# A change to a kernel

A Trainium2 kernel in raw Bass. Each change is traced through the code before it is run; then its result is given, and at the end why.

## The inputs

From the reference program:

~~~python
D_MODEL = 1024
BATCH = 1
SEQ = 128
DEPTH = 2
DEC_BATCH = 1
DEC_SEQ = 128
PAST_LEN = 128
GRID_W = 64
N_EVEN = (DEPTH + 1) // 2
N_ODD = DEPTH // 2
EPS = 1e-6
SSD_HEADS = 16
SSD_HEAD_DIM = 64
D_SSD = SSD_HEADS * SSD_HEAD_DIM
SSD_GROUPS = 2
SSD_STATE = 128
SSD_CONV = 5
SSD_CHUNK = 128
CONV_DIM = D_SSD + 2 * SSD_GROUPS * SSD_STATE
ATT_HEADS = 16
ATT_KV_HEADS = 4
ATT_REP = ATT_HEADS // ATT_KV_HEADS
ATT_HEAD_DIM = 64
D_ATT = ATT_HEADS * ATT_HEAD_DIM
ATT_KV_DIM = ATT_KV_HEADS * ATT_HEAD_DIM
WINDOW = 128
ATT_BLOCK = 128
ATT_SCALE = ATT_HEAD_DIM ** -0.5
ROPE_BASE = 10000.0
GLA_HEADS = 4
GLA_DK = D_MODEL // 2
GLA_DV = D_MODEL
GLA_HEAD_K = GLA_DK // GLA_HEADS
GLA_HEAD_V = GLA_DV // GLA_HEADS
GLA_LOWRANK = 16
GLA_GATE_NORM = 16.0
GLA_CHUNK = 64
N_EXPERT_GROUPS = 4
EXPERTS_PER_GROUP = 4
N_EXPERTS = N_EXPERT_GROUPS * EXPERTS_PER_GROUP
TOP_K = 2
D_EXPERT = 512
D_IN_EVEN = D_SSD + CONV_DIM + 2 * SSD_HEADS + D_ATT + 2 * ATT_KV_DIM
~~~

The reference program's inputs, by name, type and shape:

~~~text
x_prompt: float32 [1, 128, 1024]
x_sample: float32 [1, 128, 1024]
cache_k_attn: float32 [1, 1, 128, 4, 64]
cache_v_attn: float32 [1, 1, 128, 4, 64]
state_ssd_fwd: float32 [1, 1, 16, 64, 128]
state_ssd_bwd: float32 [1, 1, 16, 64, 128]
state_gla_fwd: float32 [1, 1, 4, 128, 256]
state_gla_bwd: float32 [1, 1, 4, 128, 256]
c: float32 [1, 1024]
c_ctx: float32 [1024]
w_ada: float32 [2, 1024, 6144]
b_ada: float32 [2, 6144]
norm_mix_w: float32 [2, 1024]
norm_ffn_w: float32 [2, 1024]
w_in_even: float32 [1, 1024, 4128]
conv_w: float32 [1, 5, 1536]
conv_b: float32 [1, 1536]
dt_bias_fwd: float32 [1, 16]
dt_bias_bwd: float32 [1, 16]
a_log_fwd: float32 [1, 16]
a_log_bwd: float32 [1, 16]
d_skip: float32 [1, 16]
ssd_norm_w: float32 [1, 1024]
attn_sink: float32 [1, 16]
w_out_even: float32 [1, 2048, 1024]
w_in_odd: float32 [1, 1024, 3104]
w_gk2_fwd: float32 [1, 16, 512]
b_gk_fwd: float32 [1, 512]
w_gk2_bwd: float32 [1, 16, 512]
b_gk_bwd: float32 [1, 512]
gla_norm_w: float32 [1, 256]
w_out_odd: float32 [1, 1024, 1024]
w_router_group: float32 [2, 1024, 4]
b_router_group: float32 [2, 4]
w_router_expert: float32 [2, 1024, 16]
b_router_expert: float32 [2, 16]
w_gate_exp: float32 [2, 16, 1024, 512]
w_up_exp: float32 [2, 16, 1024, 512]
w_down_exp: float32 [2, 16, 512, 1024]
final_norm_w: float32 [1024]
~~~

## The kernel

This version passes the check below. Parts that the changes do not touch are left out, as marked.

~~~python
from contextlib import ExitStack
import numpy as np
import concourse.bass as bass
from concourse import mybir
F32 = mybir.dt.float32
ACT = mybir.ActivationFunctionType
ALU = mybir.AluOpType
AX = mybir.AxisListType
P = 128
D = 1024
KT = D // P
T = 256
NS = 2
# ... lines 14 to 21 left out
GH, GK, GV, CH = 4, 128, 256, 64
# ... lines 23 to 34 left out
CONVW, CONVB, SSDN, GLAN, FINN, CVEC, CCTX = 128, 188, 200, 208, 210, 218, 226
(IDENT, ONES, MEAN_D, MEAN_V, LE, GE, GT, LT, BLE, BGE, BGT, BLT, COS, SIN, ROT, IOTA) = range(16)
NCONST = 17
# ... lines 38 to 66 left out
MX, NEGM, RSUM, SNKD, SNKE, RINV = 0, 16, 32, 48, 64, 80
(LG, GMAX, OHG, GEX, EPR, EL, EMX, OH1, P2, M2, OH2, DEN, GPR, LOC, CMB, VAL, VMX, SEL, RK, CNT) = \
    (0, 40, 48, 56, 64, 96, 104, 120, 128, 136, 144, 152, 156, 160, 192, 224, 232, 256, 288, 320)
def build(nc, A, O):
    with ExitStack() as ctx:
# ... lines 72 to 74 left out
        def S(name):
            if name not in sems:
                sems[name] = ctx.enter_context(nc.semaphore(name))
            return sems[name]
        ring = sb("ring", [P, RING, CHUNK])
        cst = sb("cst", [P, NCONST, P])
# ... lines 81 to 83 left out
        feat = sb("feat", [P, 2 * P])
        csilu = sb("csilu", [P, KT, NS])
        mods = sb("mods", [P, 2, 48, NS])
        rstd = sb("rstd", [P, GH, T])
# ... lines 88 to 108 left out
        tiny = sb("tiny", [P, 1024])
        need = ctx.enter_context(nc.sbuf_tensor("need", [P, 2], mybir.dt.int32))
        pref = sb("pref", [P, 4])
        eps = sb("eps", [P, 1])
        ps = ctx.enter_context(nc.psum_tensor("ps", [P, 8, 512], F32))
# ... lines 114 to 116 left out
        def W(i):
            return wide[:, i, :]
# ... lines 119 to 145 left out
        IN = ([1024 + 256 * i for i in range(6)] + [3616, 3872] + [2592 + 256 * i for i in range(4)]
              + [256 * i for i in range(4)],
              [256 * i for i in range(12)])
        n_ada = 6 * D // 256
        n_first = 2 * D // 256
# ... lines 151 to 159 left out
        for name, n in (("in0", len(IN[0])), ("out0", n_out[0]), ("moe0", NE * PER_EXPERT), ("in1", len(IN[1])), ("out1", n_out[1]), ("moe1", NE * PER_EXPERT)):
# ... lines 161 to 168 left out
            def step(ins):
                count[0] += 1
                ins.then_inc(S(name), 1)
                eng.wait_ge(S(name), count[0])
# ... lines 173 to 175 left out
        def mm(pe, out, lhsT, rhs, first, last, shared=False):
# ... lines 177 to 179 left out
        def _(sp):
            def load(n, src, k, rounds=0):
                sp.dma_start(slot(n, k), src).then_inc(S(f"landed{n % RING}"), 16)
            def wait_free(n, rounds=0):
                sp.wait_ge(S("slot_used"), rounds * RING + (n + 1 - RING))
            def ada(l, c):
                if l == 0:
                    n, rounds = c, 0
                else:
                    n, (rounds, c) = n_ada + c[1], (c[0], c[0] * per_pair + c[1])
                if l or n >= 3:
                    sp.wait_ge(S("mac_summed"), rounds * per_pair + (n - 2))
                src = A["w_ada"][l].rearrange("(k p) n -> p k n", p=P)[:, :, bass.ds(c * 256, 256)]
                sp.dma_start(a_slots[l][n % 3].rearrange("p (k n) -> p k n", k=KT), src).then_inc(S(f"ada_landed{n % 3}"), 16)
            def w_in_load(l, j):
                n = pos[f"in{l}"] + j
                if n >= RING:
                    wait_free(n)
# ... lines 198 to 207 stand in the diff
                        w_in_load(1, j)
                for j in range(n_out[l]):
                    wait_free(pos[f"out{l}"] + j)
                    load(pos[f"out{l}"] + j, w_out[l][256 * j:256 * j + 256, :].rearrange("(k p) n -> p k n", p=P), 2)
                base = pos[f"moe{l}"]
                wgu = [A[w][l].rearrange("e (k p) f -> p e k f", p=P) for w in ("w_gate_exp", "w_up_exp")]
                wd = A["w_down_exp"][l].rearrange("e (j k p) d -> p e j k d", p=P, k=2)
# ... lines 215 to 222 left out
                with sp.Fori(0, PAIRS) as i:
                    for n, (a, c) in enumerate(PAIR_ORDER):
                        if l == 0 and n in (2, 4, 6):
                            ada(1, (i, n // 2 - 1))
# ... lines 227 to 248 left out
        def _(pool):
            def load(dst, src):
                pool.dma_start(dst, src).then_inc(S("small_in"), 16)
            def spread(src, n):
                return src.rearrange("(a n) -> a n", a=1).broadcast_to([P, n])
            pool.memset(xpf, 0.0).then_inc(S("pad_zero"), 1)
            load(wdt[:, :, :], w_in[0][:, 2560:2592].rearrange("(k p) n -> p k n", p=P))
            load(dtb[:, 0:16], spread(A["dt_bias_fwd"][0], 16))
            load(dtb[:, 16:32], spread(A["dt_bias_bwd"][0], 16))
            load(alog[:, 0:16], spread(A["a_log_fwd"][0], 16))
            load(alog[:, 16:32], spread(A["a_log_bwd"][0], 16))
            load(dskb[:, :], spread(A["d_skip"][0], 16))
            load(sink[:, :], spread(A["attn_sink"][0], 16))
            for l in range(2):
                load(wr[:, l, :, 0:4], A["w_router_group"][l].rearrange("(k p) n -> p k n", p=P))
                load(wr[:, l, :, 4:20], A["w_router_expert"][l].rearrange("(k p) n -> p k n", p=P))
                load(br[:, l, 0:4], spread(A["b_router_group"][l], 4))
                load(br[:, l, 4:20], spread(A["b_router_expert"][l], 16))
            load(ckv[:, 0, :], A["cache_k_attn"][0, 0].rearrange("t h d -> t (h d)"))
            load(ckv[:, 1, :], A["cache_v_attn"][0, 0].rearrange("t h d -> t (h d)"))
            load(wlr[:, :, :], w_in[1][:, 3072:3104].rearrange("(k p) n -> p k n", p=P))
            load(wg[0:16, 0, :], A["w_gk2_fwd"][0])
            load(wg[0:16, 1, :], A["w_gk2_bwd"][0])
            load(wg[16:17, 0, :], A["b_gk_fwd"])
            load(wg[16:17, 1, :], A["b_gk_bwd"])
            pool.wait_ge(S("proj_free"), 8)
            pool.wait_ge(S("small_in"), SMALL)
            for n, keys in enumerate((kv[:, 0, 0:256], kv[:, 1, 0:256], ckv[:, 0, :])):
                pool.tensor_copy(W(5)[:, n * 512:(n + 1) * 512].rearrange("p (j a d) -> p j a d", j=KVH, a=2),
                                 keys.rearrange("p (j d) -> p j d", j=KVH)[:, :, None, :].broadcast_to([P, KVH, 2, 64])).then_inc(S("keys_twice"), 1)
# ... lines 279 to 281 left out
            pool.wait_ge(S("consts_in"), 16)
            for n in range(4):
# ... lines 284 to 286 left out
                pool.tensor_tensor(heads(U), C(GE if n % 2 else LE)[:, None, :].broadcast_to([P, HEADS, P]),
                                   tiny[:, a0:a0 + 16][:, :, None].broadcast_to([P, HEADS, P]),
                                   ALU.mult).then_inc(S("U_ready"), 1)
        @block.tensor
        def _(pe):
            def used(ins):
# ... lines 293 to 299 stand in the diff
            pe.wait_ge(S("x_in"), 32)
            for g in range(4):
# ... lines 302 to 304 left out
            def ada(bank, col, sums, n, rounds=0):
                direct = range(dve_tiles(n), KT)
                if direct:
                    w = a_slots[0][n % 3].rearrange("p (k n) -> p k n", k=KT)
                    pe.wait_ge(S(f"ada_landed{n % 3}"), 16 * (n // 3 + 1))
                for m in range(2):
                    for k in direct:
                        mm(pe, ps[:, bank, col + 2 * m:col + 2 * m + 2], w[:, k, m * P:(m + 1) * P], csilu[:, k, :], k == direct[0], False, shared=True)
                    if m == 0:
                        pe.wait_ge(S("mac"), summed(n, rounds))
                    for g in range(NS):
                        last = mm(pe, ps[:, bank, col + 2 * m + g:col + 2 * m + g + 1], sums[:, g, m * P:(m + 1) * P], cst[:, ONES, 0:1], not direct, True, shared=True)
                last.then_inc(S("mac_summed"), 1)
            def ada0(n):
                ada(0, ADA + 4 * n, a_sums[0][:, n % 4], n)
# ... lines 320 to 337 left out
            def projections(l):
                done = 0 if l == 0 else len(IN[0])
                for j in range(len(IN[l])):
# ... lines 341 to 345 left out
                    if l == 0 and j >= 2:
                        ada0(n_first + j - 2)
                if l == 0:
                    for n in (n_ada - 2, n_ada - 1):
                        ada0(n)
            def out_project(l, src):
                for c in range(n_out[l]):
                    n = pos[f"out{l}"] + c
                    wait_landed(pe, n)
                    for k in range(2):
                        t = 2 * c + k
                        if l:
                            pe.wait_ge(S("gyn"), t + 1)
                        for m in range(KT):
                            last = mm(pe, ps[:, 4 + m // 2, (m % 2) * T:(m % 2 + 1) * T], slot(n, 2)[:, k, m * P:(m + 1) * P],
                                      src(t), t == 0 and m % 2 == 0, t == 2 * n_out[l] - 1, shared=True)
                    used(last)
            def even():
# ... lines 364 to 390 left out
                for s in range(NS):
# ... lines 392 to 422 left out
                    def y_terms(h):
                        terms = [(W(4)[:, d * D + h * HP:d * D + (h + 1) * HP], W(d)[:, h * P:(h + 1) * P]) for d in range(2)]
                        if s:
                            terms += [(hTf[:, d * D + h * HP:d * D + (h + 1) * HP], W(2 + d)[:, h * P:(h + 1) * P]) for d in range(2)]
# ... lines 427 to 454 left out
                for g in range(3):
                    if g:
                        pe.wait_ge(S("yatt"), g + 1)
                    nh = 8 if g else 16
                    for i in range(nh):
                        h = 8 * (g - 1) + i if g else i
                        b, j = 64 * (h % 2), (h // 4) * P
                        i = place(i, nh)
                        if g == 0:
                            last = mm(pe, ps[:, i // 4, (i % 4) * P:(i % 4 + 1) * P], qT[b:b + 64, h // 2, tk(0)], KTC[b:b + 64, j:j + P], True, True)
                        else:
# ... lines 466 to 478 stand in the diff
                                h = 8 * (g - 1) + i if g else i
                                v0 = (h // 4) * 64
                                out = ps[64 * (h % 2):64 * (h % 2) + 64, (i // 8) if g == 0 else 0, (h // 2 % 4) * P:(h // 2 % 4 + 1) * P]
                                q = place(i, nh) * (2 if g else 1) + n
                                v = ckv[:, 1, v0:v0 + 64] if g and n == 0 else kv[:, min(g, 1), 256 + v0:320 + v0]
                                last = mm(pe, out, v, W(1)[:, q * P:(q + 1) * P], n == 0, n == 1 or g == 0)
                    last.then_inc(S("att_raw"), 1)
                pe.wait_ge(S("yatt"), 4)
                out_project(0, lambda t: zs[:, t, :] if t < KT else yatt[:, t - KT, :])
            def odd():
# ... lines 489 to 500 left out
                pe.wait_ge(S("lr"), 1)
                for c in range(4):
# ... lines 503 to 510 stand in the diff
                for c in range(4):
                    mm(pe, ps[:, 4 + c, :], C(BLT if c % 2 else BGT), W(0)[:, c * 512:(c + 1) * 512], True, True).then_inc(S("rest_raw"), 1)
# ... lines 513 to 521 left out
                for n, (s, d, ch) in enumerate(COMBOS):
# ... lines 523 to 531 left out
                for s in range(NS):
                    for h in range(GH):
                        for v in range(2):
# ... lines 535 to 537 left out
                            for d in range(2):
                                for ch in range(2):
                                    q = W(3)[:, (2 * s + d) * 512 + h * P + CH * ch:(2 * s + d) * 512 + h * P + CH * ch + CH]
                                    so = d * D + h * GV + v * P
# ... lines 542 to 548 left out
                            for n, (a, q, c0, w) in enumerate(terms):
                                last = mm(pe, ps[:, b, o + c0:o + c0 + w], a, q, n == 0, n == len(terms) - 1, shared=True)
                    last.then_inc(S("gy_raw"), 1)
                pe.wait_ge(S("gsq"), 1)
# ... lines 553 to 559 stand in the diff
                    for k in range(KT):
                        wait_h(2 * l + 1, k)
                        last = mm(pe, ps[:, 0, T + 32 * s:T + 32 * s + 20], hT[:, k, tk(s)], wr[:, l, k, :], k == 0, k == KT - 1)
                last.then_inc(S("logits"), 1)
                pe.wait_ge(S("zeroed"), 1)
                for b in range(8):
                    mm(pe, ps[:, 4 + b // 2, (b % 2) * T:(b % 2 + 1) * T], C(IDENT), zero, b % 2 == 0, True, shared=True)
# ... lines 567 to 580 left out
                for q in range(4):
                    pe.wait_ge(S("htok"), 4 * l + q + 1)
                    for i in range(4 * q, 4 * q + 4):
                        last = turn(ps[:, q, (i % 4) * P:(i % 4 + 1) * P], DISW[:, (i % 2) * D + (i // 2) * P:(i % 2) * D + (i // 2 + 1) * P])
# ... lines 585 to 587 left out
                def gate_or_up(bank, xs, n0, wait, mark):
                    na = len(xs)
                    for c in range(2):
                        for a in range(na):
                            wait(n0 + c * na + a)
                        for k in range(4):
                            for a, x in enumerate(xs):
# ... lines 595 to 657 left out
                with pe.If(most > CAP):
                    pe.sem_inc(S(f"o{l}_used"), PER_EXPERT)
                    with pe.Fori(0, NE) as e:
                        with pe.Fori(1, T // CAP) as r:
# ... lines 662 to 672 left out
                            for s in range(NS):
                                last = mm(pe, ps[0:CAP, 1, tk(s)], O_DISW[:, s * CAP:(s + 1) * CAP], C(IDENT), True, True)
# ... lines 675 to 679 left out
                            for f in range(FT):
                                last = mm(pe, ps[:, 1, f * CAP:(f + 1) * CAP], O_ACT[:, f * P:(f + 1) * P], cst[0:CAP, IDENT, 0:CAP], True, True)
# ... lines 682 to 685 left out
                            for m in range(KT):
                                last = mm(pe, ps[:, 4 + m // 2, (m % 2) * T:(m % 2 + 1) * T], O_YS[:, m * P:(m + 1) * P],
# ... lines 688 to 693 stand in the diff
            even()
            norm(1)
# ... lines 696 to 705 left out
                last.then_inc(S("y_turned"), 1)
        @block.scalar
# ... lines 708 to 714 stand in the diff
                            (CONVW, A["conv_w"][0].rearrange("t (r p) -> (t r) p", p=P)),
                            (CONVB, A["conv_b"][0].rearrange("(r p) -> r p", p=P)),
                            (SSDN, A["ssd_norm_w"][0].rearrange("(r p) -> r p", p=P)),
                            (GLAN, A["gla_norm_w"][0].rearrange("(r p) -> r p", p=P)),
                            (FINN, A["final_norm_w"].rearrange("(r p) -> r p", p=P)),
# ... lines 720 to 733 stand in the diff
                for k in range(KT):
                    act.wait_ge(S("x_ready"), KT * i + k + 1 if i else 1)
                    act.activation(hT[:, k, :], xT[:, k, :], ACT.Square).then_inc(S("sq"), 1)
                act.wait_ge(S("eps"), 1)
                act.wait_ge(S("ss"), i + 1)
                act.activation(rstd[:, 0, :], ps[:, 0, 0:T], ACT.Sqrt, bias=eps[:, :]).then_inc(S("rms"), 1)
                if i < 4:
                    l, c = i // 2, 24 * (i % 2)
                    for k in range(KT):
                        act.wait_ge(S("h_scaled"), i * KT + k + 1)
                        for s in range(NS):
                            act.activation(hT[:, k, tk(s)], hT[:, k, tk(s)], ACT.Identity, bias=mods[:, l, c + k, s:s + 1]).then_inc(S("h_ready"), 1)
            def even():
                act.wait_ge(S("dt_abs"), 1)
                act.activation(tiny[:, DTE:DTE + 64], tiny[:, DTT:DTT + 64], ACT.Exp, scale=-1.0).then_inc(S("dt_exp"), 1)
                act.activation(alog[:, :], alog[:, :], ACT.Exp).then_inc(S("dt_exp"), 1)
                act.wait_ge(S("dt_u"), 1)
                act.activation(tiny[:, DTL:DTL + 64], tiny[:, DTU:DTU + 64], ACT.Ln).then_inc(S("dt_ln"), 1)
                for j in range(16):
# ... lines 753 to 757 left out
                    dst, src, f = ((xpad[:, 2 * j:2 * j + 2, :, 2:2 + P], b.rearrange("p (a s t) -> p a s t", a=2, s=NS), ACT.Copy) if j < 6 else
                                   (kv[:, :, (j - 6) * 256:(j - 5) * 256], b2, ACT.Copy) if j < 8 else
                                   (qT[:, 2 * (j - 8):2 * (j - 8) + 2, :], b2, ACT.Copy) if j < 12 else
                                   (zs[:, 2 * (j - 12):2 * (j - 12) + 2, :], b2, ACT.Silu))
                    act.activation(dst, src, f).then_inc(S("proj_free"), 1)
                    if 6 <= j < 12:
                        p = 2 * (j - 6)
                        act.wait_ge(S("conv_done"), p + 2)
                        act.activation(xbc[:, p:p + 2, :], xbc[:, p:p + 2, :], ACT.Silu).then_inc(S("xbc_ready"), 1)
# ... lines 767 to 770 left out
                for g in range(5):
                    act.wait_ge(S("tok_turned"), g + 1)
                    dst = xtok[:, g // 2, (g % 2) * 512:(g % 2 + 1) * 512] if g < 4 else btok[:, :]
                    act.activation(dst, ps[:, 5 + g % 3, 0:512 if g < 4 else 256], ACT.Copy).then_inc(S("tok_copied"), 1)
                for g in range(4):
                    act.wait_ge(S("h0_turned"), g + 1)
                    act.activation(hTf[:, g * 512:(g + 1) * 512], ps[:, 1 + g, :], ACT.Copy).then_inc(S("h0_copied"), 1)
                act.wait_ge(S("te_raw"), 1)
                act.activation(tiny[:, TE:TE + 32], ps[:, 7, 256:288], ACT.Exp).then_inc(S("te_exp"), 1)
                unit = 0
                for s in range(NS):
                    if s:
                        act.wait_ge(S("y_raw"), 1)
                    for d in range(2):
                        for w in range(1 + s):
                            for q in range(4):
                                act.wait_ge(S("seg_raw"), unit + 1)
                                act.activation(W(2 * w + d)[:, q * 512:(q + 1) * 512], ps[:, 1 + unit % 4, :], ACT.Exp).then_inc(S("seg_exp"), 1)
                                unit += 1
                    if s == 0:
                        for q in range(4):
                            act.wait_ge(S("st_raw"), q + 1)
                            act.activation(yaf[:, q * 512:(q + 1) * 512], ps[:, 1 + q, :], ACT.Copy).then_inc(S("st_copied"), 1)
                        act.wait_ge(S("st_copied"), 4)
                        for d in range(2):
                            act.dma_start(O[4 + d][0, 0].rearrange("(i a) q n -> (a q) i n", a=2),
                                          yaf[:, d * D:(d + 1) * D].rearrange("p (i n) -> p i n", i=8)).then_inc(S("ssd_stored"), 16)
# ... lines 798 to 800 left out
                act.activation(rstd[:, 1, :], ps[:, 0, 0:T], ACT.Sqrt, bias=eps[:, :]).then_inc(S("yrms"), 1)
                for n, dst in enumerate((KTC, KTL, KTP)):
                    act.wait_ge(S("keys_turned"), n + 1)
                    act.activation(dst, ps[:, 1 + n, :], ACT.Copy).then_inc(S("keys_copied"), 1)
                for g in range(3):
                    nh, w = (8, 256) if g else (16, 128)
                    act.wait_ge(S("negm"), g + 1)
# ... lines 808 to 823 stand in the diff
                        for b in range(2):
                            act.activation(yatt[:, 4 * b:4 * b + 4, tk(0)], ps[:, b, :].rearrange("p (a t) -> p a t", a=4), ACT.Copy).then_inc(S("yatt"), 1)
                    else:
                        act.activation(yatt[:, 4 * (g - 1):4 * g, tk(1)], ps[:, 0, :].rearrange("p (a t) -> p a t", a=4), ACT.Copy).then_inc(S("yatt"), 1)
            def odd():
                for d, name in enumerate(("state_gla_fwd", "state_gla_bwd")):
                    load(W(5)[:, d * D:(d + 1) * D].rearrange("p (h v) -> p h v", h=GH),
                         A[name][0, 0].rearrange("h k v -> k h v"), "s0_in")
                act.wait_ge(S("lr_raw"), 1)
                act.wait_ge(S("lr_ones"), 1)
                act.activation(lr[0:LOWRANK, :], ps[0:16, 0, :], ACT.Copy).then_inc(S("lr"), 1)
                for j in range(12):
                    act.wait_ge(S("slot_used"), pos["in1"] + j + 1)
                    b2 = ps[:, 1 + j % 4, :].rearrange("p (a t) -> p a t", a=2)
                    dst, f = ((qT[:, 2 * j:2 * j + 2, :], ACT.Copy) if j < 2 else
                              (kv[:, :, (j - 2) * 256:(j - 1) * 256], ACT.Copy) if j < 4 else
# ... lines 840 to 849 stand in the diff
                    act.activation(W(1)[:, c * 512:(c + 1) * 512], ps[:, c, :], ACT.Exp).then_inc(S("ecs"), 1)
                    act.activation(W(2)[:, c * 512:(c + 1) * 512], ps[:, c, :], ACT.Exp, scale=-1.0).then_inc(S("ecs"), 1)
                act.wait_ge(S("rest_raw"), 4)
                for c in range(4):
                    act.activation(W(0)[:, c * 512:(c + 1) * 512], ps[:, 4 + c, :], ACT.Exp).then_inc(S("kde"), 1)
                act.wait_ge(S("state"), 4)
                for d in range(2):
                    act.dma_start(O[6 + d][0, 0].rearrange("h k v -> k h v"),
# ... lines 858 to 865 stand in the diff
                act.wait_ge(S("e_sub"), l + 1)
                act.activation(tiny[:, EL:EL + 8], tiny[:, EL:EL + 8], ACT.Exp).then_inc(S("e_exp"), 1)
                for g in range(4):
                    act.wait_ge(S("htok_raw"), 4 * l + g + 1)
                    act.activation(xtok[:, g // 2, (g % 2) * 512:(g % 2 + 1) * 512], ps[:, g, :], ACT.Copy).then_inc(S("htok"), 1)
                for q in range(4):
                    act.wait_ge(S("ct_raw"), 4 * l + q + 1)
                    act.activation(W(0)[:, q * 512:(q + 1) * 512], ps[:, q, :], ACT.Copy).then_inc(S("ct"), 1)
                base = pos[f"moe{l}"]
                def hg(n):
                    act.wait_ge(S("gathered"), n)
                    act.activation(W(1)[:, 0:512], ps[:, 0, :], ACT.Copy).then_inc(S("hg"), 1)
                def ys(i):
                    act.wait_ge(S("slot_used"), i * (2 * PER_EXPERT) + (base + 12))
                    act.activation(YS[:, 0:512], ps[:, 0, :], ACT.Copy).then_inc(S("ys"), 1)
                def pair(i, first=False, final=False):
# ... lines 882 to 885 left out
                    act.activation(SIL, ps[:, 2, :], ACT.Silu).then_inc(S("sil"), 1)
# ... lines 887 to 889 left out
                    act.activation(HT, ps[:, 2, :].rearrange("p (f c) -> p f c", f=FT), ACT.Copy).then_inc(S("ht"), 1)
# ... lines 891 to 898 left out
                with act.If(most > CAP):
                    with act.Fori(1, NE * (T // CAP - 1) + 1) as it:
                        act.wait_ge(S(f"o{l}_used"), it * PER_EXPERT + 2)
                        act.activation(O_SIL, ps[0:CAP, 2, :], ACT.Silu).then_inc(S(f"o{l}_a"), 1)
# ... lines 903 to 911 left out
            for g in range(4):
                act.wait_ge(S("y_turned"), g + 1)
                act.activation(xtok[:, g // 2, (g % 2) * 512:(g % 2 + 1) * 512], ps[:, 1 + g, :], ACT.Copy).then_inc(S("y_tok"), 1)
            act.wait_ge(S("cache_stored"), 32)
        @block.vector
        def _(dve):
# ... lines 918 to 921 left out
            dve.memset(eps[:, :], EPS).then_inc(S("eps"), 1)
# ... lines 923 to 927 left out
            dve.tensor_copy(feat[:, 0:234], ps[:, 0, 0:234]).then_inc(S("feat_ready"), 1)
# ... lines 929 to 935 left out
            def ada(l, n, rounds=0):
                src = a_slots[l][n % 3].rearrange("p (k n) -> p k n", k=KT)
                dve.wait_ge(S(f"ada_landed{n % 3}"), rounds * 16 + 16 * (n // 3 + 1))
                before = (n - 3) if l == 0 else (n - 2)
                if before > 0:
                    dve.wait_ge(S("mac_summed"), rounds * per_pair + before)
                start = summed(n - 1) if n else 0
                for k in range(dve_tiles(n)):
                    for g in range(NS):
                        out = a_sums[l][:, n % 4 if l == 0 else n % 3, g]
                        c = csilu[:, k, g:g + 1]
                        if k:
                            dve.wait_ge(S("mac"), rounds * (per_pair * KT * NS) + (start + 2 * k + g - 1))
                            ins = stt(out, src[:, k, :], c, out, ALU.mult, ALU.add)
                        else:
                            ins = ts(out, src[:, k, :], c, None, ALU.mult)
                        ins.then_inc(S("mac"), 1)
# ... lines 953 to 955 left out
            def ada0_done(n0, n1):
                dve.wait_ge(S("mac_summed"), n1)
                tt(mods[:, 0, 2 * n0:2 * n1], ps[:, 0, ADA + 4 * n0:ADA + 4 * n1].rearrange("p (r s) -> p r s", s=NS),
                   feat[:, BADA + 2 * n0:BADA + 2 * n1][:, :, None].broadcast_to([P, 2 * (n1 - n0), NS]), ALU.add).then_inc(S("mods"), 1)
                dve.wait_ge(S("mods"), 1 if n0 == 0 else 2)
                step(scales(0, *((8, NMIX) if n0 == 0 else (32, NFFN))))
            def norm(i):
                dve.wait_ge(S("rms"), i + 1)
                step(dve.reciprocal(rstd[:, 0, :], rstd[:, 0, :]))
                for k in range(KT):
                    if i == 4:
                        stt(hT[:, k, :], xT[:, k, :], feat[:, FINN + k:FINN + k + 1], rstd[:, 0, :], ALU.mult, ALU.mult).then_inc(S("y_normed"), 1)
# ... lines 968 to 983 left out
            def even():
# ... lines 985 to 997 left out
                stt(t2(DTA, 32), t2(DT, 32), -1.0, alog[:, None, :].broadcast_to([P, NS, 32]), ALU.mult, ALU.mult).then_inc(S("dtA"), 1)
# ... lines 999 to 1059 left out
                step(dve.reciprocal(rstd[:, 1, :], rstd[:, 1, :]))
                for k in range(KT):
                    last = stt(zs[:, k, :], zs[:, k, :], feat[:, SSDN + k:SSDN + k + 1], rstd[:, 1, :], ALU.mult, ALU.mult)
# ... lines 1063 to 1068 left out
                w8 = W(2)[:, 0:D].rearrange("p (k t) -> p k t", k=KT)
                step(tt(w8, ps[:, 5:7, :].rearrange("p b (k t) -> p (b k) t", k=4), C(SIN)[:, None, :].broadcast_to([P, KT, P]), ALU.mult))
                step(tt(q8, qT[:, :, tk(1)], C(COS)[:, None, :].broadcast_to([P, KT, P]), ALU.mult))
                step(tt(q8, q8, w8, ALU.add))
                k4 = KR.rearrange("p (k t) -> p k t", k=4)
                w4 = W(2)[:, D:D + 512].rearrange("p (k t) -> p k t", k=4)
                step(tt(w4, ps[:, 4, :].rearrange("p (k t) -> p k t", k=4), C(SIN)[:, None, :].broadcast_to([P, 4, P]), ALU.mult))
                step(tt(k4, KTL.rearrange("p (k t) -> p k t", k=4), C(COS)[:, None, :].broadcast_to([P, 4, P]), ALU.mult))
                tt(k4, k4, w4, ALU.add).then_inc(S("rope"), 1)
                done = 0
                for g in range(3):
                    nh, w = (8, 256) if g else (16, 128)
# ... lines 1081 to 1083 left out
                    step(dve.tensor_reduce(tiny[:, MX:MX + nh], sc, AX.X, ALU.max))
                    sk = sink[:, h0:h0 + nh].rearrange("p (i a) -> p a i", a=2)
                    def eo(c):
                        return tiny[:, c:c + nh].rearrange("p (a i) -> p a i", a=2)
                    step(stt(eo(MX), eo(MX), SCALE, sk, ALU.mult, ALU.max))
                    step(ts(tiny[:, NEGM:NEGM + nh], tiny[:, MX:MX + nh], -1.0, None, ALU.mult))
                    tt(eo(SNKD), sk, eo(MX), ALU.subtract).then_inc(S("negm"), 1)
                    done += nh + 1
                    dve.wait_ge(S("p_exp"), done)
# ... lines 1093 to 1099 stand in the diff
                step(dve.memset(xpf[:, 0:1024], 0.0))
                for s in range(NS):
                    dve.wait_ge(S("gk_turned"), s + 1)
                    dve.tensor_copy(qT[:, 4:8, tk(s)], ps[:, 5 + s, :].rearrange("p (h t) -> p h t", h=GH)).then_inc(S("gk_copied"), 1)
                for c in range(4):
                    dve.wait_ge(S("gate_raw"), c + 1)
# ... lines 1106 to 1114 stand in the diff
                for c in range(4):
                    dve.wait_ge(S("ecs"), 2 * c + 2)
                    s = c // 2
# ... lines 1118 to 1125 left out
                for s in range(NS):
                    for d in range(2):
                        dve.wait_ge(S("gatt_raw"), 2 * s + d + 1)
                        for ch in range(2):
                            r = slice(CH * ch, CH * ch + CH)
                            src = ps[r, 2 * s + d, :].rearrange("p (h t) -> p h t", h=GH)[:, :, r]
                            step(tt((ATB if d else ATT)[r, s, :, r], src, cst[r, GE if d else LE, r][:, None, :].broadcast_to([CH, GH, CH]), ALU.mult))
# ... lines 1133 to 1139 left out
                for n, (s, d, ch) in enumerate(COMBOS):
# ... lines 1141 to 1144 left out
                    if s == 0 and first:
                        dve.tensor_copy(dst[:, d * D:(d + 1) * D].rearrange("p (b w) -> p b w", b=2), ps[:, b:b + 2, :]).then_inc(S("state"), 1)
                        dve.wait_ge(S("state"), n + 1)
                    else:
                        before = W(5) if s else W(2)
                        for h in range(GH):
                            o = d * D + h * GV
# ... lines 1152 to 1154 left out
                            if h < GH - 1:
                                step(last)
                        last.then_inc(S("state"), 1)
# ... lines 1158 to 1167 stand in the diff
                residual(1, 16, 4)
            def first_of_max(dst, src, mx):
                p4 = pref[:, None, :].broadcast_to([P, NS, 4])
                step(tt(t2(VAL, 4), src, mx.broadcast_to([P, NS, 4]), ALU.is_equal))
                step(tt(t2(VAL, 4), t2(VAL, 4), p4, ALU.mult))
                step(dve.tensor_reduce(tiny[:, VMX:VMX + 2], t2(VAL, 4), AX.X, ALU.max))
                step(tt(dst, t2(VAL, 4), t2(VMX, 1).broadcast_to([P, NS, 4]), ALU.is_equal))
            def moe(l):
# ... lines 1176 to 1178 left out
                step(tt(lg, ps[:, 0, T:T + 64].rearrange("p (s n) -> p s n", s=NS)[:, :, 0:20], br[:, l:l + 1, :].broadcast_to([P, NS, 20]), ALU.add))
                step(dve.tensor_reduce(tiny[:, GMAX:GMAX + 2], lg[:, :, 0:4], AX.X, ALU.max))
                tt(t2(GEX, 4), lg[:, :, 0:4], t2(GMAX, 1).broadcast_to([P, NS, 4]), ALU.subtract).then_inc(S("g_sub"), 1)
                first_of_max(t2(OHG, 4), lg[:, :, 0:4], t2(GMAX, 1))
                for s in range(NS):
                    ep = tiny[:, EPR + 16 * s:EPR + 16 * s + 16]
                    step(tt(ep.rearrange("p (e g) -> p g e", g=4), lg[:, s, 4:20].rearrange("p (g e) -> p g e", g=4),
                            tiny[:, OHG + 4 * s:OHG + 4 * s + 4][:, :, None].broadcast_to([P, 4, 4]), ALU.mult))
                step(dve.tensor_reduce(tiny[:, EL:EL + 8], tiny[:, EPR:EPR + 32].rearrange("p (e g) -> p e g", g=4), AX.X, ALU.add))
                step(dve.tensor_reduce(tiny[:, EMX:EMX + 2], t2(EL, 4), AX.X, ALU.max))
                tt(t2(EL, 4), t2(EL, 4), t2(EMX, 1).broadcast_to([P, NS, 4]), ALU.subtract).then_inc(S("e_sub"), 1)
                dve.wait_ge(S("g_exp"), l + 1)
                step(dve.tensor_reduce(tiny[:, GPR:GPR + 2], t2(GEX, 4), AX.X, ALU.add))
                step(dve.reciprocal(tiny[:, GPR:GPR + 2], tiny[:, GPR:GPR + 2]))
# ... lines 1193 to 1199 left out
                step(dve.reciprocal(tiny[:, DEN:DEN + 2], tiny[:, DEN:DEN + 2]))
# ... lines 1201 to 1203 left out
                step(tt(t2(LOC, 4), t2(LOC, 4), t2(DEN, 1).broadcast_to([P, NS, 4]), ALU.mult))
# ... lines 1205 to 1236 left out
                def pair(i, first=False, final=False):
# ... lines 1238 to 1248 left out
                    if l == 0:
                        n = 2 * per_pair
                        dve.wait_ge(S("mac_summed"), i * per_pair + (n_ada + per_pair))
                        tt(mods[:, 1, bass.ds(i * n, n), :], ps[:, 3, 0:2 * n].rearrange("p (r s) -> p r s", s=NS),
                           feat[:, bass.ds(i * n + (BADA + 48), n)][:, :, None].broadcast_to([P, n, NS]), ALU.add).then_inc(S("mods"), 1)
# ... lines 1254 to 1266 left out
                with dve.If(most > CAP):
                    with dve.Fori(0, NE) as e:
                        with dve.Fori(1, T // CAP) as r:
# ... lines 1270 to 1274 left out
                            tt(dp, iota[:, None, :].broadcast_to([P, NS, CAP]), rk.broadcast_to([P, NS, CAP]), ALU.is_equal).then_inc(S(f"o{l}_d"), 1)
                            dve.wait_ge(S(f"o{l}_d"), it)
                            tt(dw, dp, cw.broadcast_to([P, NS, CAP]), ALU.mult).then_inc(S(f"o{l}_v"), 1)
# ... lines 1278 to 1290 left out
            dve.wait_ge(S("csilu"), 2)
# ... lines 1292 to 1310 left out
def kernel(**inputs):
# ... lines 1312 to 1315 left out
    for name in _INS:
        a = np.ascontiguousarray(inputs[name])
        arrays[f"in_{name}_dram"] = a
        args[name] = nc.dram_tensor(f"in_{name}_dram", a.shape, F32, kind="ExternalInput").ap()
    arrays["in_consts_dram"] = constants()
    args["consts"] = nc.dram_tensor("in_consts_dram", (P, NCONST, P), F32, kind="ExternalInput").ap()
# ... lines 1322 to 1325 left out
~~~

## The check

Each version is built for the chip and then run in the instruction-level simulator with its race detector on. The run must end, and the outputs must be finite and agree with the reference within bounds. A version can fail by a data race, a semaphore race, a deadlock, NaN or inf, wrong values, a read of memory that it has not written, or a refusal by the build. The simulator fills memory that was never written with NaN and refuses most reads of bytes that still belong to an earlier tile.

## Change 1, to the kernel above

~~~diff
--- before.py
+++ after.py
@@ -198,10 +198,13 @@
                 load(n, w_in[l][:, IN[l][j]:IN[l][j] + 256].rearrange("(k p) n -> p k n", p=P), KT)
             for c in range(3):
                 ada(0, c)
-            for c in range(3, n_ada):
-                if c - 3 < len(IN[0]):
-                    w_in_load(0, c - 3)
+            for c in range(3, n_first):
                 ada(0, c)
+            for j in range(len(IN[0])):
+                w_in_load(0, j)
+                if j >= 1 and n_first + j - 1 < n_ada:
+                    ada(0, n_first + j - 1)
+            ada(0, n_ada - 1)
             for l in range(2):
                 if l:
                     for j in range(len(IN[1])):
@@ -293,7 +296,7 @@
                 ins.then_inc(S("slot_used"), 1)
             def turn(out, in_, n=P):
                 return pe.transpose(out, in_, cst[0:n, IDENT, 0:n])
-            pe.wait_ge(S("consts_in"), 16)
+            pe.wait_ge(S("ident_in"), 16)
             pe.wait_ge(S("rows_in"), 160)
             turn(ps[:, 0, 0:P], rows[:, 0, :])
             turn(ps[:, 0, P:P + 106], rows[0:106, 1, :], 106).then_inc(S("rows_turned"), 1)
@@ -466,13 +469,17 @@
                             mm(pe, ps[:, i // 2, (i % 2) * T:(i % 2) * T + P], qT[b:b + 64, h // 2, tk(1)], KTP[b:b + 64, j:j + P], True, True)
                             last = mm(pe, ps[:, i // 2, (i % 2) * T + P:(i % 2) * T + T], QR[b:b + 64, (h // 2) * P:(h // 2 + 1) * P], KR[b:b + 64, j:j + P], True, True)
                     last.then_inc(S("scores"), 1)
-                    pe.wait_ge(S("probs"), g + 1)
                     if g:
-                        pe.wait_ge(S("pT_copied"), 4 * g)
+                        pe.wait_ge(S("pT_low"), 2 * g)
+                        pe.wait_ge(S("pT_high"), 2 * g)
                     for i in range(16):
+                        if i % 8 == 0:
+                            pe.wait_ge(S("probs"), 2 * g + i // 8 + 1)
                         last = turn(ps[:, 4 + i // 4, (i % 4) * P:(i % 4 + 1) * P], W(0)[:, i * P:(i + 1) * P])
-                    last.then_inc(S("probs_turned"), 1)
-                    pe.wait_ge(S("pT_copied"), 4 * (g + 1))
+                        if i % 8 == 7:
+                            last.then_inc(S("probs_turned"), 1)
+                    pe.wait_ge(S("pT_low"), 2 * (g + 1))
+                    pe.wait_ge(S("pT_high"), 2 * (g + 1))
                     for i0 in range(0, nh, 2):
                         for n in range(2 if g else 1):
                             for i in (i0, i0 + 1):
@@ -503,8 +510,8 @@
                     b, d = (5 + c) % 8, c % 2
                     mm(pe, ps[:, b, :], lr[:, d * T + (c // 2) * P:d * T + (c // 2 + 1) * P], wg[:, d, :], True, True).then_inc(S("gate_raw"), 1)
                 pe.wait_ge(S("proj_free"), 28)
-                pe.wait_ge(S("g_ready"), 4)
                 for c in range(4):
+                    pe.wait_ge(S("g_ready"), c + 1)
                     for h in range(GH):
                         last = mm(pe, ps[:, c, h * P:(h + 1) * P], W(0)[:, c * 512 + h * P:c * 512 + (h + 1) * P], C(BGE if c % 2 else BLE), True, True)
                     last.then_inc(S("cs_raw"), 1)
@@ -553,7 +560,8 @@
                 for h in range(GH):
                     for v in range(2):
                         last = mm(pe, ps[:, 4 + h // 2, (h % 2) * T:(h % 2 + 1) * T], C(MEAN_V), W(3)[:, (2 * h + v) * T:(2 * h + v + 1) * T], v == 0, v == 1)
-                last.then_inc(S("gss"), 1)
+                    if h % 2:
+                        last.then_inc(S("gss"), 1)
                 out_project(1, lambda t: yatt[:, t, :])
             def moe(l):
                 for s in range(NS):
@@ -688,6 +696,7 @@
                                           O_CT, False, False, shared=True)
                             last.then_inc(S(f"o{l}_p"), 1)
             pe.wait_ge(S("csilu"), 2)
+            pe.wait_ge(S("consts_in"), 16)
             for n in range(n_first):
                 ada0(n)
             norm(0)
@@ -708,7 +717,6 @@
         def _(act):
             def load(dst, src, name):
                 act.dma_start(dst, src).then_inc(S(name), 16)
-            load(cst[:, :, :], A["consts"], "consts_in")
             for lo, src in ((BADA, A["b_ada"].rearrange("l (r p) -> (l r) p", p=P)),
                             (NMIX, A["norm_mix_w"].rearrange("l (r p) -> (l r) p", p=P)),
                             (NFFN, A["norm_ffn_w"].rearrange("l (r p) -> (l r) p", p=P)),
@@ -720,14 +728,16 @@
                             (CVEC, A["c"][0].rearrange("(r p) -> r p", p=P)),
                             (CCTX, A["c_ctx"].rearrange("(r p) -> r p", p=P))):
                 load(rows[lo % P:lo % P + src.shape[0], lo // P, :], src, "rows_in")
+            load(cst[:, IDENT:IDENT + 1, :], A["consts"][:, IDENT:IDENT + 1, :], "ident_in")
+            load(cst[:, IDENT + 1:, :], A["consts"][:, IDENT + 1:, :], "consts_in")
             load(xtok[:, 0, :], A["x_prompt"][0], "x_in")
             load(xtok[:, 1, :], A["x_sample"][0], "x_in")
+            act.wait_ge(S("feat_ready"), 1)
+            act.activation(csilu[:, :, 0], feat[:, CCTX:CCTX + KT], ACT.Silu).then_inc(S("csilu"), 1)
+            act.activation(csilu[:, :, 1], feat[:, CVEC:CVEC + KT], ACT.Silu).then_inc(S("csilu"), 1)
             for d, name in enumerate(("state_ssd_fwd", "state_ssd_bwd")):
                 load(W(2)[:, d * D:(d + 1) * D].rearrange("p (i n) -> p i n", i=8),
                      A[name][0, 0].rearrange("(i a) q n -> (a q) i n", a=2), "h0_in")
-            act.wait_ge(S("feat_ready"), 1)
-            act.activation(csilu[:, :, 0], feat[:, CCTX:CCTX + KT], ACT.Silu).then_inc(S("csilu"), 1)
-            act.activation(csilu[:, :, 1], feat[:, CVEC:CVEC + KT], ACT.Silu).then_inc(S("csilu"), 1)
             def norm(i):
                 if i == 3:
                     act.wait_ge(S("gla_stored"), 32)
@@ -808,16 +818,16 @@
                     sc = ps[:, 0:4, :].rearrange("p b (h w) -> p (b h) w", w=w)
                     pr = W(0).rearrange("p (h w) -> p h w", w=w)
                     if g:
-                        act.wait_ge(S("probs_turned"), g)
+                        act.wait_ge(S("probs_turned"), 2 * g)
                     for h in range(nh):
                         act.activation(pr[:, h, :], sc[:, h, :], ACT.Exp, scale=SCALE, bias=tiny[:, NEGM + h:NEGM + h + 1],
                                        accum_out=tiny[:, RSUM + h:RSUM + h + 1]).then_inc(S("p_exp"), 1)
                     act.activation(tiny[:, SNKE:SNKE + nh], tiny[:, SNKD:SNKD + nh], ACT.Exp).then_inc(S("p_exp"), 1)
-                    act.wait_ge(S("probs_turned"), g + 1)
+                    act.wait_ge(S("probs_turned"), 2 * g + 1)
                     if g:
                         act.wait_ge(S("att_raw"), g)
-                    for q in range(4):
-                        act.activation(W(1)[:, q * 512:(q + 1) * 512], ps[:, 4 + q, :], ACT.Copy).then_inc(S("pT_copied"), 1)
+                    for q in range(2):
+                        act.activation(W(1)[:, q * 512:(q + 1) * 512], ps[:, 4 + q, :], ACT.Copy).then_inc(S("pT_low"), 1)
                     act.wait_ge(S("att_raw"), g + 1)
                     if g == 0:
                         act.wait_ge(S("ssd_stored"), 32)
@@ -840,10 +850,13 @@
                               (xtok[:, :, (j - 4) * 256:(j - 3) * 256], ACT.Copy) if j < 8 else
                               (zs[:, 2 * (j - 8):2 * (j - 8) + 2, :], ACT.Silu))
                     act.activation(dst, b2, f).then_inc(S("proj_free"), 1)
-                act.wait_ge(S("gate_abs"), 4)
-                act.activation(W(1), W(1), ACT.Exp, scale=-1.0).then_inc(S("gate_exp"), 1)
-                act.wait_ge(S("gate_exp"), 1)
-                act.activation(W(1), W(1), ACT.Ln, bias=1.0).then_inc(S("gate_exp"), 1)
+                halves = [W(1)[:, a * D:(a + 1) * D] for a in range(2)]
+                for a, x in enumerate(halves):
+                    act.wait_ge(S("gate_abs"), 2 * a + 2)
+                    act.activation(x, x, ACT.Exp, scale=-1.0).then_inc(S("gate_exp"), 1)
+                for a, x in enumerate(halves):
+                    act.wait_ge(S("gate_exp"), a + 1)
+                    act.activation(x, x, ACT.Ln, bias=1.0).then_inc(S("gate_ln"), 1)
                 act.wait_ge(S("g_ready"), 4)
                 for c in range(4):
                     act.wait_ge(S("cs_raw"), c + 1)
@@ -858,8 +871,9 @@
                                   hTf[:, d * D:(d + 1) * D].rearrange("p (h v) -> p h v", h=GH)).then_inc(S("gla_stored"), 16)
                 act.wait_ge(S("gy"), 2)
                 act.activation(W(3), yaf, ACT.Square).then_inc(S("gsq"), 1)
-                act.wait_ge(S("gss"), 1)
-                act.activation(rstd[:, :, :].rearrange("p (b h) t -> p b (h t)", b=2), ps[:, 4:6, :], ACT.Sqrt, bias=eps[:, :]).then_inc(S("grms"), 1)
+                for b in range(2):
+                    act.wait_ge(S("gss"), b + 1)
+                    act.activation(rstd[:, 2 * b:2 * b + 2, :].rearrange("p h t -> p (h t)"), ps[:, 4 + b, :], ACT.Sqrt, bias=eps[:, :]).then_inc(S("grms"), 1)
             def moe(l):
                 act.wait_ge(S("g_sub"), l + 1)
                 act.activation(tiny[:, GEX:GEX + 8], tiny[:, GEX:GEX + 8], ACT.Exp).then_inc(S("g_exp"), 1)
@@ -1093,7 +1107,13 @@
                     step(tt(tiny[:, RINV:RINV + nh], tiny[:, RSUM:RSUM + nh], tiny[:, SNKE:SNKE + nh], ALU.add))
                     step(dve.reciprocal(tiny[:, RINV:RINV + nh], tiny[:, RINV:RINV + nh]))
                     pr = W(0).rearrange("p (h w) -> p h w", w=w)
-                    tt(pr, pr, tiny[:, RINV:RINV + nh][:, :, None].broadcast_to([P, nh, w]), ALU.mult).then_inc(S("probs"), 1)
+                    for a in (0, nh // 2):
+                        tt(pr[:, a:a + nh // 2], pr[:, a:a + nh // 2], tiny[:, RINV + a:RINV + a + nh // 2][:, :, None].broadcast_to([P, nh // 2, w]), ALU.mult).then_inc(S("probs"), 1)
+                    dve.wait_ge(S("probs_turned"), 2 * g + 2)
+                    if g:
+                        dve.wait_ge(S("att_raw"), g)
+                    for q in (2, 3):
+                        dve.tensor_copy(W(1)[:, q * 512:(q + 1) * 512], ps[:, 4 + q, :]).then_inc(S("pT_high"), 1)
                 dve.wait_ge(S("slot_used"), pos["out0"] + n_out[0])
                 residual(0, 16, 2)
             def odd():
@@ -1106,9 +1126,9 @@
                     x, y = W(0)[:, c * 512:(c + 1) * 512], W(1)[:, c * 512:(c + 1) * 512]
                     step(dve.tensor_copy(x, ps[:, (5 + c) % 8, :]))
                     stt(y, x, -1.0, x, ALU.mult, ALU.max).then_inc(S("gate_abs"), 1)
-                dve.wait_ge(S("gate_exp"), 2)
                 for c in range(4):
                     x, y = W(0)[:, c * 512:(c + 1) * 512], W(1)[:, c * 512:(c + 1) * 512]
+                    dve.wait_ge(S("gate_ln"), c // 2 + 1)
                     stt(x, x, 0.0, y, ALU.min, ALU.subtract).then_inc(S("g_ready"), 1)
                 dve.wait_ge(S("gk_copied"), 2)
                 dve.wait_ge(S("proj_free"), 16 + 4)
@@ -1158,10 +1178,11 @@
                 for s in range(NS):
                     dve.wait_ge(S("gy_raw"), s + 1)
                     dve.tensor_copy(yatt[:, :, tk(s)], ps[:, 2 * s:2 * s + 2, :].rearrange("p b (k t) -> p (b k) t", k=4)).then_inc(S("gy"), 1)
-                dve.wait_ge(S("grms"), 1)
-                step(dve.reciprocal(rstd[:, :, :], rstd[:, :, :]))
                 dve.wait_ge(S("proj_free"), 28)
                 for i in range(KT):
+                    if i % 2 == 0:
+                        dve.wait_ge(S("grms"), i // 4 + 1)
+                        step(dve.reciprocal(rstd[:, i // 2, :], rstd[:, i // 2, :]))
                     step(stt(yatt[:, i, :], yatt[:, i, :], feat[:, GLAN + i % 2:GLAN + i % 2 + 1], rstd[:, i // 2, :], ALU.mult, ALU.mult))
                     tt(yatt[:, i, :], yatt[:, i, :], zs[:, i, :], ALU.mult).then_inc(S("gyn"), 1)
                 dve.wait_ge(S("slot_used"), pos["out1"] + n_out[1])
~~~

### Trace

1. Hunks in order.
 - SP: the order of layer-0 `ada` and `w_in` loads.
 - PE: the first wait becomes `ident_in`.
 - PE attention: `probs`, `probs_turned` counted in halves; `pT_copied` becomes `pT_low` and `pT_high`.
 - PE odd: `g_ready` waited per c, banks 0-3.
 - PE: `gss` incremented twice, banks 4 and 5.
 - PE: `consts_in` waited before `ada0`.
 - ACT: consts load split in two, after the rows; h0 loads moved after `csilu`.
 - ACT attention: copies q=0,1 only.
 - ACT gate: Exp and Ln in halves of W(1), new `gate_ln`.
 - ACT: `grms` per bank, rstd in two pieces.
 - DVE attention: probabilities in halves, then copies of banks 6,7.
 - DVE gate: `gate_ln` waits.
 - DVE: reciprocal per head under `grms` i//4+1.

2. SP order. n_ada = 24, n_first = 8, 16 `in0` chunks. The first loops load ada 0..7. Then j=0 loads w_in 0; j=1 loads w_in 1 and ada 8; j=8 ada 15; j=15 ada 22; the tail loads ada 23. Each is loaded once, ascending, so the n % 3 slots and `ada_landed` counts hold. Can it hang? Load n waits `mac_summed` >= n-2, which PE's `ada0(n-3)` meets. For n=15 that is `ada0(12)`, called in projection j=6, while SP has already issued w_in up to 8. For n=22, `ada0(19)` is in projection 13, and w_in 15 is out. A ring wait for chunk j asks for chunk j-RING done, and PE gets there with ada up to j-RING+5, which SP issued at index j-RING-2. No cycle. DVE's ada calls are in left-out lines, but load order stays ascending in n.

3. Constants. `turn` reads `cst[0:n, IDENT, 0:n]`, covered by `pe.wait_ge(S("ident_in"), 16)`. ONES is first read in `ada0`, after the new `consts_in` wait; the MEAN matrices come later in PE order. Pool waits `consts_in` 16 itself. The second load covers indices 1..16, so each index has one writer. `rows_in` is still 10 loads = 160. DVE's early lines are left out; its printed C(SIN) and C(COS) reads follow PE results that follow `consts_in`. The h0 load of W(2) only starts later, after `feat_ready`, and still raises `h0_in`.

4. Attention counts. g=0: nh=16, w=128, halves are W(0) columns 0..1023 and 1024..2047; g=1,2: nh=8, w=256, the same columns. PE at i=0 waits `probs` 2g+1 and at i=8 2g+2; turns 0-7 read columns 0..1023 and fill banks 4,5; turns 8-15 fill 6,7. `probs_turned` is 2g+1 after i=7 and 2g+2 after i=15. ACT copies banks 4,5 at 2g+1 while PE writes 6,7: different banks. DVE copies 6,7 at 2g+2. Closed.

5. Attention reuse. Is W(1) overwritten while PE reads it? ACT and DVE both wait `att_raw` g for g>0, and for g=0 the `probs_turned` wait follows all of PE's earlier matmuls, which the Trainium skill's tensor engine page says complete in program order. Is W(0) overwritten early? `act.wait_ge(S("probs_turned"), 2 * g)` precedes the next Exp. PE's value matmuls read all of W(1) after both `pT_low` and `pT_high` reach 2(g+1); the next group's turns wait 2g of each. The score banks 0-3 are rewritten after `yatt`. RINV is rewritten after `probs_turned` 2g+2, which implies both multiplies ended. DVE's last wait needs only PE's turns, so nothing waits in a ring. The DVE copy is fp32 from PSUM to SBUF, which is legal.

6. Gate halves. `gate_abs` 2 and 4 release W(1) columns 0..1023 and 1024..2047. Exp raises `gate_exp` to 1, 2; Ln waits a+1 and raises `gate_ln`; DVE at c=0,1 waits 1 and at c=2,3 waits 2. PE at c waits `g_ready` c+1 and writes bank c. Bank 0 also held the fourth gate product ((5+3) % 8 = 0), but DVE's `step` on that copy ends before any `g_ready`. Banks 1-4 are freed by `proj_free` 28. ACT still waits `g_ready` 4 before overwriting W(1), and `rest_raw` follows all four. Sound.

7. GLA norm, values. h=0,1 write bank 4, then `gss` is 1; h=2,3 write bank 5, then `gss` is 2. ACT b=0 reads bank 4 into rstd heads 0,1; b=1 reads bank 5 into heads 2,3. Each piece is 2 x 256 = 512 columns, so shapes agree. DVE at i=0,2 waits `grms` 1 and takes heads 0,1; at i=4,6 it waits 2 and takes heads 2,3. The reciprocals see the right data.

8. GLA norm, banks afterwards. PE's next act is `out_project(1, ...)`, writing `ps[:, 4 + m // 2, ...]`, banks 4..7. At t=0 its waits are the weights' landing and `gyn` >= 1. What does `gyn` 1 prove? DVE at i=0 waits `grms` >= 1, does the reciprocal of head 0, the stt and the tt, then increments. `grms` 1 is met by ACT's b=0, which read bank 4 only. At t=0, m=2 and m=3 write bank 5, m=2 with the first flag. ACT's b=1 reads `ps[:, 5, :]` and ends with `grms` 2, first waited for at i=4, so only `gyn` 5 carries it.

9. Does anything else order ACT's bank 5 read before t=0? ACT's FIFO order does not help: the increment from b=0 fires when b=0 completes, not when b=1 does. `proj_free` 28 is older. `wait_landed` concerns a weight DMA; no printed wait of SP's on its `out1` loads involves `grms`. `gss` 2 runs from PE to ACT, the wrong way. Before the change a single `grms` increment covered banks 4 and 5, so `gyn` 1 implied both reads were done. The PE write and ACT read of bank 5 for t=0 are now unordered. The Trainium skill's PSUM page says the hardware does not arbitrate two engines on one bank and quadrant; it raises an error and reads can return wrong data. ACT's read may usually finish while DVE does its three operations, but no wait makes it so.

10. Weighing. The SP order, constants, attention halves and gate halves all close on printed waits. The split of `grms` leaves the bank 5 read by ACT's second Sqrt with no path to `out_project(1)` at t=0. That missing order is there on every schedule, so a detector that follows waits should report it ahead of any wrong value. The forecast is a data race on PSUM bank 5 between the scalar and tensor engines.

Verdict before the run: it fails with a data race (chance of passing: 6 in 100).

### Result

The version failed with a data race.

~~~text
PsumBankConflict: PSUM bank conflict (core 0): PE WRITE(ps) and the earlier Activation READ(ps) both use PSUM bank 5, partitions 0-31, and nothing orders them: the earlier instruction is Activation instruction #288 and engine PE is only synchronized with Activation instructions through #287.
Prior Instruction I-3874 : ACT Activation wait:S[gss]>=2 out=[dt.float32@rstd_set+512:[[1024, 128], [1, 512]]] in=[dt.float32@ps_set+2560:[[4096, 128], [1, 512]], dt.float32@eps_set:[[1, 128], [1, 1]], 1, 0] func=ActivationFunctionType.Sqrt  update:S[grms]++1
Current Instruction I-2721 :  PE Matmult out=[dt.float32@ps_set+2560:[[4096, 128], [1, 256]]] in=[dt.float32@yatt_set:[[2048, 128], [1, 256]], dt.float32@ring_set+256:[[12288, 128], [1, 128]]] start_tensor_calc=True stop_tensor_calc=False tile_size=(128, 128) tile_position=(0, 0) 
~~~

## Trying a fix

Step 8 found it. The earlier instruction, ACT's #288, is the b=1 Sqrt reading bank 5 after `gss` 2; PE, synchronized through #287, writes 256 columns there. The repair must order `grms` 2 before that write; a PE wait keeps DVE's per-head start.

~~~diff
--- before.py
+++ after.py
@@ -563,4 +563,5 @@
                     if h % 2:
                         last.then_inc(S("gss"), 1)
+                pe.wait_ge(S("grms"), 2)
                 out_project(1, lambda t: yatt[:, t, :])
             def moe(l):
~~~

`grms` reaches 2 only when both Sqrt reads have completed, so every write of `out_project(1)` to banks 4 and 5 follows them. No cycle arises: ACT's Sqrts need `gss` 1 and 2, which PE raises before this wait, and `eps`. The count is the full total, so no later increment can race it. The split norm, gate and attention stay. The remaining risk is a fault that the first stop hid, in the later expert layers or in the values, which the change barely touches. Chance of passing: 93 in 100.

The patched version passed the check.

The run confirms that the missing order on bank 5 was the fault and that the added wait closes no cycle in the simulator; the patched version was not run on a chip. The patch cures the fault. It gives up the overlap of ACT's second Sqrt with the t=0 products for banks 4, 6 and 7; a wait at t=0 just before m=2 would leave those of bank 4 free.

## Why change 1 failed

The deciding rule is the Trainium skill's PSUM rule: two engines on one bank and quadrant must be ordered by semaphore. A chip does not arbitrate: if the accesses overlap, it raises an error and reads can return wrong data. The simulator's report shows that nothing orders the two accesses; it does not show them overlapping on a chip. In the passing kernel one Sqrt read `ps[:, 4:6, :]` with one increment, so the first `gyn` vouched for both banks.

The trace in hindsight. Steps 8 and 9 decided it, and both hold. One sentence slips without changing a conclusion: step 5 says that DVE's last wait needs only PE's turns, but for g > 0 the last wait before its copies is `att_raw` g, raised by the earlier group's value matmuls, which PE issues before these turns, so there is still no ring. The patched version keeps the SP order, constants, attention and gate changes, so the closings of steps 2 to 6 stand in the simulator, though no run tested any of those hunks alone. Step 2 left DVE's ada calls, and step 3 DVE's early lines, to left-out code; both said so.

To carry over. When one PSUM read over several banks is split into per-bank reads with a count each, follow each count to the next writer of its bank: a consumer released by the first count no longer vouches for the later reads.
